# A change to a kernel

A Trainium2 kernel in raw Bass. Each change is traced through the code before it is run; then its result is given, and at the end why.

## The inputs

From the reference program:

~~~python
D_MODEL = 1024
BATCH = 1
SEQ = 2048
DEPTH = 1
DEC_BATCH = 8
DEC_SEQ = 1
PAST_LEN = 2048
PAGE_SIZE = 128
HEAD_DIM = 64
N_HEADS = 8
D_ATT = N_HEADS * HEAD_DIM
D_CONV = D_MODEL - D_ATT
D_MIX = D_ATT + D_CONV
DILATED_CFGS = ((128, 1), (512, 4), (2048, 16))
WIN_MAX = max(w for w, _ in DILATED_CFGS)
ATT_BLK = 128
CONV_W = 31
NUM_BUCKETS = 32
MAX_DISTANCE = WIN_MAX
N_GROUPS = 4
EXPERTS_PER_GROUP = 8
N_EXPERTS = N_GROUPS * EXPERTS_PER_GROUP
TOP_K = 2
D_EXPERT = 512
EXPERT_BLK = 128
EPS = 1e-6
NEG_INF = -1e30
D_IN = 3 * D_ATT + 2 * D_CONV
kernel_name = 'hybrid_dilated_attn_conformer_conv_hmoe_step'
_drawn_inputs = setup_inputs
def setup_inputs(seed: int = 0) -> dict:
    key = jax.random.key(seed)
    ks = jax.random.split(key, 26)
    nrm = lambda k, s, sc: jax.random.normal(k, s, jnp.float32) * sc
    D = D_MODEL
    return {
        'x_prompt': nrm(ks[0], (BATCH, SEQ, D), 1.0),
        'x_sample': nrm(ks[1], (DEC_BATCH, DEC_SEQ, D), 1.0),
        'cache_k': nrm(ks[2], (DEPTH, DEC_BATCH, WIN_MAX, N_HEADS, HEAD_DIM), 1.0),
        'cache_v': nrm(ks[3], (DEPTH, DEC_BATCH, WIN_MAX, N_HEADS, HEAD_DIM), 1.0),
        'state_conv': nrm(ks[4], (DEPTH, DEC_BATCH, CONV_W - 1, D_CONV), 0.5),
        'c_prompt': nrm(ks[5], (BATCH, D), 1.0),
        'c_sample': nrm(ks[6], (DEC_BATCH, D), 1.0),
        'rel_bias': nrm(ks[7], (NUM_BUCKETS, N_HEADS), 0.1),
        'w_ada': nrm(ks[8], (DEPTH, D, 6 * D), 0.5 * D ** -0.5),
        'b_ada': nrm(ks[9], (DEPTH, 6 * D), 0.01),
        'g_norm1': 1.0 + nrm(ks[10], (DEPTH, D), 0.01),
        'w_in': nrm(ks[11], (DEPTH, D, D_IN), D ** -0.5),
        'conv_w': nrm(ks[12], (DEPTH, CONV_W, D_CONV), CONV_W ** -0.5),
        'conv_b': nrm(ks[13], (DEPTH, D_CONV), 0.01),
        'ln_g': 1.0 + nrm(ks[14], (DEPTH, D_CONV), 0.01),
        'ln_b': nrm(ks[15], (DEPTH, D_CONV), 0.01),
        'w_out': nrm(ks[16], (DEPTH, D_MIX, D), D_MIX ** -0.5),
        'g_norm2': 1.0 + nrm(ks[17], (DEPTH, D), 0.01),
        'w_router_group': nrm(ks[18], (DEPTH, D, N_GROUPS), D ** -0.5),
        'b_router_group': nrm(ks[19], (DEPTH, N_GROUPS), 0.01),
        'w_router_expert': nrm(ks[20], (DEPTH, D, N_EXPERTS), D ** -0.5),
        'b_router_expert': nrm(ks[21], (DEPTH, N_EXPERTS), 0.01),
        'w_expert_gate': nrm(ks[22], (DEPTH, N_EXPERTS, D, D_EXPERT), D ** -0.5),
        'w_expert_up': nrm(ks[23], (DEPTH, N_EXPERTS, D, D_EXPERT), D ** -0.5),
        'w_expert_down': nrm(ks[24], (DEPTH, N_EXPERTS, D_EXPERT, D), D_EXPERT ** -0.5),
        'g_final': 1.0 + nrm(ks[25], (D,), 0.01),
    }
def setup_inputs(seed=0):
    import zlib
    import numpy as np
    out = dict(_drawn_inputs(seed))
    spreads = {}
    factors = {'rel_bias': 8.0,
     'b_ada': 3.798,
     'g_norm1': 5.799,
     'conv_b': 8.0,
     'ln_g': 8.0,
     'ln_b': 8.0,
     'g_norm2': 7.69,
     'b_router_group': 8.0,
     'b_router_expert': 15.304,
     'g_final': 32.063}
    for name, (base, spread) in spreads.items():
        noise = np.random.default_rng([zlib.crc32(name.encode()), seed]).standard_normal(out[name].shape)
        drawn = base * np.exp(spread * noise) if base else spread * noise
        out[name] = jnp.asarray(drawn.astype(out[name].dtype))
    for name, factor in factors.items():
        out[name] = (out[name] * factor).astype(out[name].dtype)
    return out
~~~

## The kernel

This version passes the check below. Parts that the changes do not touch are left out, as marked.

~~~python
from contextlib import ExitStack
import math
import numpy as np
import concourse.bass as bass
import concourse.mybir as mybir
from concourse.alu_op_type import AluOpType as ALU
F32 = mybir.dt.float32
F32R = mybir.dt.float32r
I32 = mybir.dt.int32
U32 = mybir.dt.uint32
ACT = mybir.ActivationFunctionType
AX = mybir.AxisListType
ds = bass.ds
P = 128
SEQ = 2048
DEC = 8
D = 1024
KD = D // P
HEADS = 8
DH = 64
DATT = HEADS * DH
DCONV = D - DATT
KC = DCONV // P
# ... lines 24 to 29 left out
GROUPS = 4
PER = 8
NEXP = GROUPS * PER
# ... lines 33 to 36 left out
TILES = SEQ // P
# ... lines 38 to 46 left out
MOD_FIRST = 2 * D // 512
def t5_bucket(dist):
    n = np.maximum(np.asarray(dist), 0)
    half = BUCKETS // 2
# ... lines 51 to 106 left out
def decoder_step(nc, t, const_at, stop_after=99):
    with ExitStack() as whole:
# ... lines 109 to 111 left out
        def const(name, rows=P):
            n, w = const_at[name]
            return K[0:rows, n:n + w]
# ... lines 115 to 137 left out
        with ExitStack() as both:
# ... lines 139 to 156 left out
            state["rows"] = [both.enter_context(nc.sbuf_tensor(f"O{n}", [P, DATT], F32)) for n in range(2)]
# ... lines 158 to 187 left out
    def sem(name):
        mine.append(nc.alloc_semaphore(name))
        return mine[-1]
# ... lines 191 to 202 left out
def setup_and_projection(nc, t, dr, const, K, const_at, state):
# ... lines 204 to 209 left out
    with ExitStack() as ctx:
        def sb(name, shape, dt=F32):
            return ctx.enter_context(nc.sbuf_tensor(name, shape, dt))
        def ps(name, shape):
            return ctx.enter_context(nc.psum_tensor(name, shape, F32))
        sem = stage_semaphores(nc, ctx)
# ... lines 216 to 220 left out
        SSQ, MS, RSTD, SSQD, MSD, RSTDD = (STATS[:, n:n + 1] for n in range(6))
# ... lines 222 to 243 left out
        ident_in, c_in, rb_in, band_in, b_in, g_in, taps_in = (sem(f"{x}_in") for x in ("ident", "c", "rb", "band", "ada_b", "g1", "taps"))
# ... lines 245 to 277 left out
        with nc.Block() as block:
            @block.sync
            def _(sp):
# ... lines 281 to 285 left out
                for s in range(ADA + 4 * CHUNKS):
# ... lines 287 to 293 left out
                    else:
                        n, ks = quarter(s)
# ... lines 296 to 391 left out
            def _(act):
# ... lines 393 to 398 left out
                nc.scalar.copy(CT[:], TP[:, :, 0:32]).then_inc(ct_ready, 1)
# ... lines 400 to 410 left out
                for b in range(3):
                    nc.scalar.copy(VE[b], PJ[0:HEADS, b, 0:VEC]).then_inc(vec_ready, 1)
                nc.scalar.copy(state["decbias"][:], PJ[0:DEC * HEADS, 3, 0:3 * P + 3]).then_inc(bias_taken, 1)
                def upper(s):
                    n, ks = quarter(s)
                    act.wait_ge(ring_in[s % 4], s // 4 * 16 + 16)
                    nc.scalar.copy(WH[:, n, ks], RING[:, s % 4]).then_inc(hi_ready, 1)
# ... lines 418 to 428 left out
                def take_turned(tile):
# ... lines 430 to 432 left out
                    for half in range(2):
                        ks = slice(half * KD // 2, (half + 1) * KD // 2)
                        nc.scalar.copy(HTH[:, ks], TP[:, ks]).then_inc(hth_ready, 1)
                def take_glu(tile):
# ... lines 437 to 441 left out
                    for c in range(KC):
                        nc.scalar.copy(GEXT[:, c, slot_of(tile, c)], GT[:, c]).then_inc(ext_ready, 1)
# ... lines 444 to 464 left out
                nc.scalar.copy(HT, TP[:, 0:2]).then_inc(ht_ready, 1)
                squares(0, P)
                act.wait_ge(taps_psum, 1)
                nc.scalar.copy(taps, GT[:, :, 0:TAPS + 1]).then_inc(taps_ready, 1)
                act.wait_ge(gain_ready, 1)
                nc.scalar.copy(SHIFT.rearrange("p (n q c) -> p n q c", n=2, q=4), picked_rows(0)).then_inc(shift_ready, 1)
# ... lines 471 to 492 left out
            def _(dve):
# ... lines 494 to 519 left out
                def lower_chunk(n, parts=range(4)):
                    for k in parts:
                        s = ADA + 4 * n + k
                        dve.wait_ge(hi_ready, s - ADA + 1)
                        ks = quarter(s)[1]
                        nc.vector.tensor_tensor(WL[:, n, ks], RING[:, s % 4], WH[:, n, ks], ALU.subtract).then_inc(lo_ready, 1)
# ... lines 526 to 532 left out
                def rest_of_turned(tile):
                    for half in range(2):
                        ks = slice(half * KD // 2, (half + 1) * KD // 2)
                        dve.wait_ge(hth_ready, 2 * tile + half + 1)
                        nc.vector.tensor_tensor(HTL[:, ks], TP[:, ks], HTH[:, ks], ALU.subtract).then_inc(htl_ready, 1)
# ... lines 538 to 541 left out
                def convolved(tile):
                    dve.wait_ge(ext_ready, KC * (tile + 1))
# ... lines 544 to 588 left out
            def _(pe):
# ... lines 590 to 592 left out
                    mm = nc.tensor.transpose(TP[:, k, 0:32], CN[:, k * P:(k + 1) * P], const("ident", 32)[:, 0:32])
# ... lines 594 to 615 left out
                    mm = nc.tensor.transpose(GT[:, c, 0:TAPS + 1], CW[:, c * P:(c + 1) * P], const("ident")[0:TAPS + 1, 0:TAPS + 1])
# ... lines 617 to 625 left out
                    mm = nc.tensor.transpose(TP[:, n], XQ[:, n], const("ident"))
# ... lines 627 to 649 left out
                        mm = nc.tensor.transpose(TP[:, k], H[:, k * P:(k + 1) * P], const("ident"))
                    mm.then_inc(h_turned, 1)
                def turn_glu(tile):
                    pe.wait_ge(glu_ready, tile + 1)
                    if tile:
                        pe.wait_ge(ext_ready, KC * tile)
# ... lines 656 to 659 left out
                        mm = nc.tensor.transpose(GT[:, c], SIG[:, c * P:(c + 1) * P], const("ident"))
# ... lines 661 to 707 left out
def prompt_attention(nc, t, dr, const, state):
# ... lines 709 to 737 left out
    def rounds(engine, body, spans=((0, 0), (1, 2), (3, 3), (4, 7), (8, 8), (9, 10), (11, 11))):
# ... lines 739 to 747 left out
    def wait(engine, signal, value):
        if not (isinstance(value, int) and value <= 0):
            engine.wait_ge(signal, value)
    with ExitStack() as ctx:
        def sb(name, shape, dt=F32):
            return ctx.enter_context(nc.sbuf_tensor(name, shape, dt))
        def ps(name, shape):
            return ctx.enter_context(nc.psum_tensor(name, shape, F32))
        sem = stage_semaphores(nc, ctx)
# ... lines 757 to 807 left out
        with nc.Block() as block:
            @block.sync
            def _(sp):
# ... lines 811 to 821 left out
                def free(g, signal, value):
                    wait(sp, signal, value)
# ... lines 824 to 867 left out
            def _(pool):
# ... lines 869 to 884 left out
                for at in range(BLOCKS - 4):
                    r, n1 = place(at)
                    store(Round(at // 4, at % 4, at // 4), branch(at), r, n1 * P)
                    if at == 30:
                        pool.wait_ge(conv_step, KC * CONV)
# ... lines 890 to 897 left out
                pool.wait_ge(conv_out, 16 * KC)
# ... lines 899 to 901 left out
            def _(dve):
                def convolve(first, last):
                    for x in range(first, min(last, KC * CONV)):
# ... lines 905 to 910 left out
                        elif j == 1:
                            wait(dve, conv_step, 2 * CONV * n)
# ... lines 913 to 926 left out
                def maxima(g):
                    b, wide = branch(g.at), keys(g.at) * P
                    ml = ML[g.q]
                    wait(dve, ml_out[g.q], 16 * g.first if g.fixed else g.step * 16)
                    for hh in range(2):
                        dve.wait_ge(s_done, g.count(0, 2, hh + 1))
                        wait(dve, exp_done, g.count(1, 2, hh + 1))
# ... lines 934 to 974 left out
            def _(act):
                def take_qk(g, back):
                    act.wait_ge(q_turned, g.count(back, 1, 1))
                    nc.scalar.copy(QT[(g.q - back) % 2][:], XP[:]).then_inc(qt_ready, 1)
                    act.wait_ge(k_turned, g.count(back, 1, 1))
                    nc.scalar.copy(KT[:, :, (g.q - back) % 4], TB[0][:]).then_inc(kt_ready, 1)
                def take_rows(g, back):
# ... lines 982 to 985 left out
                    elif g.fixed:
                        wait(act, o_out[n], 16 * ((g.at - back) // 2))
                    else:
                        act.wait_ge(o_out[n], g.step * 32 + 16 * ((g.q - back) // 2))
                    nc.scalar.copy(O[n][:], XP[:].rearrange("p a b -> p (a b)")).then_inc(o_taken, 1)
                def take_probs(g, back):
                    if keys(g.at - back) == 2:
                        for u in range(2):
                            act.wait_ge(wide_turned, g.among(True, back, 4, u + 1))
                            nc.scalar.copy(PTS[:, u], TB[u][:]).then_inc(wide_first, 1)
# ... lines 996 to 1009 left out
                def ahead(g):
# ... lines 1011 to 1013 left out
                    for n, at in enumerate((14, 34)):
                        if g == at:
                            if n:
                                act.wait_ge(conv_out, 16 * KC)
                            act.dma_start(QB[n], dr["dec"][0:1, 4 * n:4 * n + 4].to_broadcast([P, 4, DATT])).then_inc(dq_in[n], 16)
                    for x, at, products in ((0, 33, 0), (1, 35, 0), (2, 36, 0), (3, 40, 8), (4, 41, 8), (5, 42, 8), (6, 43, 8),
                                            (7, 47, 16), (8, 47, 16)):
                        if g == at:
                            if x < 2:
                                act.wait_ge(mx_done, 8 * (x + 1) * 4 * SEGMENT)
                            elif x == 2:
                                act.wait_ge(conv_out, 16 * KC)
                            else:
                                act.wait_ge(dec_products, products)
                            col, ks = (MOD_FIRST + x // 2) * 512, slice(x % 2 * KD // 2, (x % 2 + 1) * KD // 2)
                            act.dma_start(state["ada"][x], t["w_ada"][0].rearrange("(k p) n -> p k n", p=P)[:, ks, col:col + 512]).then_inc(state["ada_in"][x], 16)
# ... lines 1030 to 1054 left out
            def _(pe):
# ... lines 1056 to 1062 left out
                        mm = nc.tensor.transpose(XP[:, h], QN[q % 2][:, h * P:(h + 1) * P], const("ident"))
# ... lines 1064 to 1071 left out
                        mm = nc.tensor.transpose(TB[0][:, h], KN[q % 2][:, h * P:(h + 1) * P], const("ident"))
                    mm.then_inc(k_turned, 1)
                def scores(g):
# ... lines 1075 to 1077 left out
                    for hh in range(2):
                        wait(pe, nm_ready, g.count(1, 2, hh + 1))
# ... lines 1080 to 1094 left out
                        mm = nc.tensor.transpose(XP[:, h], OTS[:, h], const("ident"))
# ... lines 1096 to 1101 left out
                        mm = nc.tensor.transpose(TB[u % 2][:, n], PR[head // HH][:, head % HH, k * P:(k + 1) * P], const("ident"))
                    mm.then_inc(wide_turned if nk == 2 else narrow_turned, 1)
                def probs_taken(g, back, u):
                    if keys(g.at - back) == 1:
                        pe.wait_ge(narrow_taken, g.among(False, back, 2, u + 1))
                    elif u < 2:
# ... lines 1108 to 1110 left out
                def values(g, back, u):
                    nk, q = keys(g.at - back), (g.q - back) % 4
                    if u == 0:
                        step = (g.at - back) // 4 if g.fixed else None
                        pe.wait_ge(v_in[q], 16 * step + 16 if g.fixed else g.step * 16 + 16 * ((g.q - back) // 4 + 1))
                        wait(pe, ot_taken, g.count(back))
# ... lines 1117 to 1180 left out
def decode_mixers(nc, t, dr, const, const_at, state):
    TS = TAPS - 1
    KEYS = 3 * P
    BH = DEC * HEADS
    CV, SC, dv_in = state["dec_v"], state["dec_sums"], state["dec_in"][2]
    with ExitStack() as ctx:
        def sb(name, shape, dt=F32):
            return ctx.enter_context(nc.sbuf_tensor(name, shape, dt))
        def ps(name, shape):
            return ctx.enter_context(nc.psum_tensor(name, shape, F32))
        sem = stage_semaphores(nc, ctx)
# ... lines 1192 to 1210 left out
        STP, PTP, CP = ps("STP", [BH, 3, P]), ps("PTP", [P, 3, BH]), ps("CP", [DEC, DCONV])
        OD = [ps(f"OD{g}", [P, DATT]) for g in range(2)]
        SMALL = ps("SMALLD", [BH, HEADS])
        N0P, P8P, AT = SMALL[:, 0:1], SMALL[0:DEC], CP
        MP = [ps(f"MPD{p}", [P, P]) for p in range(2)]
# ... lines 1216 to 1222 left out
        with nc.Block() as block:
# ... lines 1224 to 1254 left out
            def _(act):
                def take_modulation(chunks):
                    for n in chunks:
                        act.wait_ge(mod_in_psum, n + 1)
                        nc.scalar.copy(MO[:, n], MP[n % 2][:]).then_inc(mod_ready, 1)
# ... lines 1260 to 1266 left out
                nc.scalar.copy(N0[:], N0P).then_inc(new_there, 1)
# ... lines 1268 to 1271 left out
                nc.scalar.copy(P8[:], P8P).then_inc(p8_ready, 1)
# ... lines 1273 to 1280 left out
            def _(dve):
# ... lines 1282 to 1313 left out
                nc.vector.tensor_tensor(CVN[:], CP[:], CVN[:], ALU.add).then_inc(cstep, 1)
# ... lines 1315 to 1337 left out
            def _(pe):
# ... lines 1339 to 1354 left out
                for n in range(3):
                    mm = nc.tensor.transpose(STP[:, n], SC[:, n], const("ident"))
# ... lines 1357 to 1362 left out
                for n in range(3):
                    mm = nc.tensor.transpose(PTP[:, n], SS[:, n * P:(n + 1) * P], const("ident")[0:BH, 0:BH])
# ... lines 1365 to 1368 left out
                for n in range(2):
                    mm = nc.tensor.matmul(CP[:], const("tapsum", 4 * TS)[:, n * DEC:(n + 1) * DEC], ST[:, n], start=n == 0, stop=n == 1)
# ... lines 1371 to 1384 left out
def output_projection_and_routing(nc, t, dr, const, const_at, state):
# ... lines 1386 to 1392 left out
    def there(tile, last=TILES):
        return not isinstance(tile, int) or 0 <= tile <= last
    def wait(engine, signal, value):
        if not (isinstance(value, int) and value <= 0):
            engine.wait_ge(signal, value)
    def rows_of(tile):
        return DEC if isinstance(tile, int) and tile == TILES else P
    def which_of(tile):
        return 1 if isinstance(tile, int) and tile == TILES else 0
    with ExitStack() as ctx:
        def sb(name, shape, dt=F32):
            return ctx.enter_context(nc.sbuf_tensor(name, shape, dt))
        def ps(name, shape):
            return ctx.enter_context(nc.psum_tensor(name, shape, F32))
        sem = stage_semaphores(nc, ctx)
        NR = GROUPS + NEXP
# ... lines 1409 to 1415 stand in the diff
        MIX = sb("MIX", [P, D])
        sb("MIX_PAD", [P, P // 4])
        MTH, MTL = sb("MT_H", [P, KD, P], F32R), sb("MT_L", [P, KD, P], F32R)
        HA = KD // 2
# ... lines 1420 to 1422 left out
        X2, SQ, SSQ, MS, RSTD, H2, H2T = sb("X2", [P, D]), sb("SQ3", [P, D]), sb("SSQ3", [P, 1]), sb("MS3", [P, 1]), sb("RSTD3", [P, 1]), sb("H2", [P, D]), sb("H2T", [P, KD, P])
        LOG, G8, GM, GI, GF, NG = sb("LOG", [P, NR]), sb("G8", [P, 8]), sb("GM", [P, 8]), sb("GI", [P, 8], U32), sb("GF", [P, 1]), sb("NG", [P, 1])
        GE, ZG, OG, LS, L8, V8, I8, I2 = (sb("GE", [P, GROUPS]), sb("ZG", [P, 1]), sb("OG", [P, GROUPS]), sb("LS", [P, GROUPS, PER]), sb("L8", [P, PER]),
# ... lines 1426 to 1432 left out
        BR = sb("BR", [P, NR])
        FULL, SMALL1, INDEX = (sb(x, [P, NEXP]) for x in ("FULLS", "SMALL1", "RUNINDEX"))
        SUMS = [sb(f"SUMS{n}", [P, 2, 2 * NEXP]) for n in range(2)]
        HEADS_ = sb("RUNHEADS", [P, NEXP + 1])
# ... lines 1437 to 1444 stand in the diff
        astep, exp_b, att_ready, conv_turned, bn_done, ln_rs, y_norm, th_ready = (
            sem("astep"), sem("exp_b"), sem("att_ready"), sem("conv_turned"), sem("bn_done"), sem("ln_rs"), sem("y_norm"), sem("th3_ready"))
        mix_turned, proj_done, x2_half, x2_ready, ssq_ready, rstd_half, rstd_ready, h2_half, h2_ready = (
            sem("mix_turned"), sem("proj_done"), sem("x2_half"), sem("x2_ready"), sem("ssq3_ready"), sem("rstd3_half"), sem("rstd3_ready"), sem("h2_half"), sem("h2_ready"))
        h2_turned, h2t_ready, logits_done, rstep, gmax_ready, group_exp, gap_ready, gap_exp, picked, rank_done, counted, slot_ready = (
            sem("h2_turned"), sem("h2t_ready"), sem("logits_done"), sem("rstep"), sem("gmax_ready"), sem("group_exp"), sem("gap_ready"), sem("gap_exp"), sem("picked"),
            sem("rank_done"), sem("counted"), sem("slot_ready"))
        att_half, cstep, w_done, kstep = sem("att_half"), sem("choose_step"), sem("w_done"), sem("rank_step")
# ... lines 1453 to 1455 left out
        with nc.Block() as block:
            @block.sync
            def _(sp):
# ... lines 1459 to 1467 left out
                def first_expert(name, n):
# ... lines 1469 to 1471 left out
                    for half in range(2):
                        ks = slice(half * KD // 2, half * KD // 2 + KD // 2)
                        sp.dma_start(dst[:, ks], w[:, ks]).then_inc(state["first_in"][n][half], 16)
                def round_(i):
# ... lines 1476 to 1480 left out
                    if there(i - 1):
                        sp.wait_ge(x2_ready, i * 16)
                        n = rows_of(i - 1)
                        sp.dma_start(dr["x2"][ds(behind, n)], X2[0:n]).then_inc(x2_out, 16)
                    if there(i + 2, TILES - 1):
                        wait(sp, conv_turned, taken)
# ... lines 1487 to 1493 left out
                    if there(i - 1):
                        sp.wait_ge(h2_ready, i)
                        n = rows_of(i - 1)
                        sp.dma_start(dr["h2"][ds(behind, n)], H2[0:n]).then_inc(h2_out, 16)
                    if there(i + 2, TILES - 1):
                        wait(sp, att_ready, taken)
# ... lines 1500 to 1506 stand in the diff
                        first_expert("w_expert_gate", 0)
                    if isinstance(i, int) and i == TILES - 1:
                        first_expert("w_expert_up", 1)
                load(0, 0)
# ... lines 1511 to 1516 left out
            def _(pool):
                pool.iota(state["token"][:], [[P, ALLT]], base=0, channel_multiplier=1).then_inc(preset, 1)
                pool.memset(CNT[:], 0.0).then_inc(preset, 1)
                pool.memset(G8[:], -3e38).then_inc(preset, 1)
# ... lines 1521 to 1526 stand in the diff
                    pool.wait_ge(ln_rs, i * 4 + 1)
                    wait(pool, y_norm, i)
                    pool.tensor_tensor(RS[:], VE[:], const("neghalf"), ALU.pow).then_inc(ln_rs, 1)
                    pool.wait_ge(ln_rs, i * 4 + 2)
# ... lines 1531 to 1548 left out
                def place(i, rows):
                    wait(pool, slot_out, i * 32)
# ... lines 1551 to 1555 left out
                    pool.tensor_copy(column("rank", i), R2[:, None, :]).then_inc(rank_kept, 1)
# ... lines 1557 to 1567 left out
                def round_(i):
                    if there(i - 1):
                        add_rows(i - 1, rows_of(i - 1))
                    if there(i - 3):
                        keep_weight(i - 3)
                    if there(i - 1):
                        scale(i - 1)
                    if there(i + 1, TILES - 1):
                        normalise(i + 1)
                    if there(i - 3):
                        place(i - 3, rows_of(i - 3))
                    if there(i - 2):
# ... lines 1580 to 1590 left out
            def _(act):
# ... lines 1592 to 1594 left out
                def take_att(i):
# ... lines 1596 to 1598 left out
                    nc.scalar.copy(MTH[:, 0:HA], TPS[:, 0:HA]).then_inc(att_hi, 1)
                def take_conv(i):
                    if isinstance(i, int) and i == DECT:
                        nc.scalar.copy(MTH[:, HA:], TPS[:, HA:]).then_inc(conv_hi, 1)
# ... lines 1603 to 1606 left out
                    for c in range(KC):
                        nc.scalar.activation(TH[:, c], TPS[:, HA + c], ACT.Tanh, scale=LNH[:, 0, c:c + 1], bias=LNH[:, 1, c:c + 1])
                        ins = nc.scalar.activation(YT[:, c], TPS[:, HA + c], ACT.Identity, scale=LN[:, 0, c:c + 1], bias=LN[:, 1, c:c + 1])
                    ins.then_inc(th_ready, 1)
                def take_swish(i):
                    act.wait_ge(swished, i + 1)
                    nc.scalar.copy(MTH[:, HA:], YT[:]).then_inc(conv_hi, 1)
                def upper(k):
                    act.wait_ge(wo_in[k // 2], 16)
                    nc.scalar.activation(WOH[:, k], WO[:, k], ACT.Copy, scale=1.0 if k < HA else 0.5).then_inc(w_hi_ready, 1)
                def squares(i, rows):
                    act.wait_ge(x2_ready, i * 16 + 16)
                    nc.scalar.activation(SQ[0:rows], X2[0:rows], ACT.Square, scale=D ** -0.5, accum_out=SSQ[0:rows]).then_inc(ssq_ready, 1)
# ... lines 1620 to 1625 stand in the diff
                    act.wait_ge(gap_ready, i + 1)
                    nc.scalar.activation(EV[:], DV[:], ACT.Exp).then_inc(gap_exp, 1)
                act.dma_start(CC[:], dr["conv"].rearrange("(c p) s -> p c s", p=P)[:, :, 0:P]).then_inc(cc_in, 16)
                with nc.allow_non_contiguous_dma(reason="a channel of the norm's gain and bias to each partition"):
                    act.dma_start(LN[:, 0], t["ln_g"].rearrange("o (c p) -> p (o c)", p=P)).then_inc(ln_in, 16)
                    act.dma_start(LN[:, 1], t["ln_b"].rearrange("o (c p) -> p (o c)", p=P)).then_inc(ln_in, 16)
                act.sem_inc(x2_out, 16)
                act.sem_inc(h2_out, 16)
                def conv_norm(i):
                    act.wait_ge(ln_rs, i * 4 + 4)
                    wait(act, mix_turned, i)
                    nc.scalar.activation(MIX[:, DATT:], CP[:].rearrange("p c t -> p (c t)"), ACT.Identity, scale=RS[:], bias=NMR[:]).then_inc(y_norm, 1)
                def round_(i):
                    if there(i - 1):
                        take_h2(i - 1)
                    if isinstance(i, int) and i == -1:
                        for k in range(HA):
# ... lines 1643 to 1648 stand in the diff
                            upper(k)
                    if there(i):
                        squares(i, rows_of(i))
                    if there(i + 1, TILES - 1):
                        take_swish(i + 1)
                    if there(i - 1):
                        route_exps(i - 1)
                    if there(i + 2, TILES - 1):
# ... lines 1657 to 1662 left out
            def _(dve):
# ... lines 1664 to 1687 left out
                def moments(i):
                    dve.wait_ge(conv_turned, i + 1)
                    nc.vector.bn_stats(BS[:], CP[:].rearrange("p c t -> p (c t)")).then_inc(bn_done, 1)
                    dve.wait_ge(bn_done, i * 2 + 1)
                    nc.vector.memset(PAUSE[:], 0.0)
                    nc.vector.bn_aggr(MV[:], BS[:]).then_inc(bn_done, 1)
                def att_rest(i):
                    dve.wait_ge(att_hi, i + 1)
                    nc.vector.tensor_tensor(MTL[:, 0:HA], TPS[:, 0:HA], MTH[:, 0:HA], ALU.subtract).then_inc(att_lo, 1)
                def swish(i):
                    if isinstance(i, int) and i == DECT:
                        return
                    dve.wait_ge(th_ready, i + 1)
                    stt(YT[:], TH[:], 1.0, YT[:], ALU.add, ALU.mult).then_inc(swished, 1)
                def conv_rest(i):
                    src = TPS[:, HA:] if isinstance(i, int) and i == DECT else YT[:]
# ... lines 1704 to 1708 left out
                def gated(i, rows, which):
                    dve.wait_ge(proj_done, i + 1)
                    dve.wait_ge(x2_out, i * 16 + 16)
                    wait(dve, h2_half, i)
                    nc.vector.tensor_tensor(X2[0:rows], OP[0:rows], GATE[0:rows, which], ALU.mult).then_inc(x2_half, 1)
# ... lines 1714 to 1716 left out
                def norm(i, rows, which):
                    dve.wait_ge(rstd_ready, i + 1)
                    dve.wait_ge(h2_out, i * 16 + 16)
                    wait(dve, h2_turned, i)
                    stt(H2[0:rows], X2[0:rows], RSTD[0:rows], GAIN[0:rows, which], ALU.mult, ALU.mult).then_inc(h2_half, 1)
                def take_logits(i):
                    dve.wait_ge(logits_done, i + 1)
                    wait(dve, rank_done, i)
                    if isinstance(i, int) and i == 0:
                        dve.wait_ge(bias_in, 32)
                    nc.vector.tensor_tensor(LOG[:], LP[:], BR[:], ALU.add).then_inc(logits_taken, 1)
                RST = 9
                def route(i):
# ... lines 1730 to 1735 left out
                    step(nc.vector.tensor_copy(G8[:, 0:GROUPS], LOG[:, 0:GROUPS]))
# ... lines 1737 to 1741 left out
                    step(nc.vector.tensor_scalar(OG[:], const("iota")[:, 0:GROUPS], GF[:], None, ALU.is_equal))
                    step(nc.vector.tensor_tensor(LS[:], LOG[:, GROUPS:].rearrange("p (g e) -> p g e", e=PER), OG[:, :, None].to_broadcast([P, GROUPS, PER]), ALU.mult))
# ... lines 1744 to 1749 left out
                def choose(i):
                    nc.vector.tensor_copy(I2[:], I8[:, 0:2]).then_inc(cstep, 1)
                    dve.wait_ge(cstep, i * 5 + 1)
                    wait(dve, expert_kept, i)
                    stt(EID[:], GF[:].to_broadcast([P, 2]), float(PER), I2[:], ALU.mult, ALU.add).then_inc(cstep, 1)
                    dve.wait_ge(cstep, i * 5 + 2)
                    nc.vector.tensor_tensor(OH[:], const("iota")[:, None, :].to_broadcast([P, 2, NEXP]), EID[:, :, None].to_broadcast([P, 2, NEXP]), ALU.is_equal).then_inc(cstep, 1)
                    dve.wait_ge(cstep, i * 5 + 3)
                    nc.vector.tensor_tensor(A[:], OH[:, 0], OH[:, 1], ALU.add).then_inc(picked, 1)
                def weigh(i):
                    dve.wait_ge(gap_exp, i + 1)
                    wait(dve, weight_kept, i)
# ... lines 1762 to 1766 left out
                def rank(i, rows):
                    dve.wait_ge(rank_done, i + 1)
                    nc.vector.tensor_tensor(CNT[0:rows], CNT[0:rows], A[0:rows], ALU.add).then_inc(counted, 1)
                    nc.vector.tensor_tensor(RSEL[:], OH[:], RP[:, None, :].to_broadcast([P, 2, NEXP]), ALU.mult).then_inc(kstep, 1)
                    dve.wait_ge(kstep, i * 2 + 1)
                    wait(dve, rank_kept, i)
                    nc.vector.tensor_reduce(R2[:], RSEL[:], AX.X, ALU.add).then_inc(kstep, 1)
                    dve.wait_ge(kstep, i * 2 + 2)
                    wait(dve, slot_copied, i)
                    stt(SLOT[:], EID[:], float(CAP), R2[:], ALU.mult, ALU.add).then_inc(slot_ready, 1)
                    dve.wait_ge(counted, i + 1)
# ... lines 1778 to 1810 left out
                    dve.wait_ge(table_ready, 1)
                def round_(i):
                    if there(i - 1):
                        gated(i - 1, rows_of(i - 1), which_of(i - 1))
                    if there(i - 3):
# ... lines 1816 to 1842 stand in the diff
                    if there(i + 1, TILES - 1):
                        branches(i + 1)
                    if there(i - 1):
                        shifted(i - 1, rows_of(i - 1), which_of(i - 1))
                    if there(i + 1, TILES - 1):
                        branch_shares(i + 1)
                        wait(dve, mix_turned, i + 1)
                        attended(i + 1)
                    if isinstance(i, int) and i == -1:
                        dve.wait_ge(ln_in, 32)
                        nc.vector.tensor_scalar(LNH[:], LN[:], 0.5, None, ALU.mult).then_inc(lnh_ready, 1)
# ... lines 1854 to 1857 left out
                nc.vector.tensor_copy(state["count"][:], NP_[:]).then_inc(count_ready, 1)
# ... lines 1859 to 1862 left out
            def _(pe):
                def turn_conv(i):
# ... lines 1865 to 1867 left out
                    for c in range(KC):
                        mm = nc.tensor.transpose(CP[:, c], CC[:, c], const("ident"))
                    mm.then_inc(conv_turned, 1)
                def turn_mix(i, dec=False):
# ... lines 1872 to 1882 left out
                    for k in range(KD):
                        mm = nc.tensor.transpose(TPS[:, k], MIX[:, k * P:(k + 1) * P], const("ident"))
                    mm.then_inc(mix_turned, 1)
                def project(i):
# ... lines 1887 to 1889 left out
                    def products(x, w, ks, start=False, stop=False):
                        for n in range(D // 512):
                            for k in ks:
                                mm = nc.tensor.matmul(OP[:, n * 512:(n + 1) * 512], x[:, k], w[:, k, n * 512:(n + 1) * 512],
                                                      start=start and k == ks[0], stop=stop and k == ks[-1])
                        return mm
                    for ks, hi, lo in ((range(HA), att_hi, att_lo), (range(HA, KD), conv_hi, conv_lo)):
                        pe.wait_ge(hi, i + 1)
# ... lines 1898 to 1903 stand in the diff
                            pe.wait_ge(w_lo_ready, ks[-1] + 1)
                        mm = products(MTH, WOL, ks, stop=ks[0] == HA)
                    mm.then_inc(proj_done, 1)
                def turn_h2(i):
                    pe.wait_ge(h2_ready, i + 1)
                    for k in range(KD):
                        mm = nc.tensor.transpose(HPS[:, k], H2[:, k * P:(k + 1) * P], const("ident"))
                    mm.then_inc(h2_turned, 1)
                def logits(i):
# ... lines 1913 to 1923 stand in the diff
                        pe.wait_ge(counted, i)
                        pe.wait_ge(kstep, i * 2)
                    nc.tensor.matmul(RP[:], const("before", rows), A[0:rows], start=True, stop=False)
                    nc.tensor.matmul(RP[:], const("ones"), CNT[:], start=False, stop=True).then_inc(rank_done, 1)
# ... lines 1928 to 1933 stand in the diff
                        ranks(i - 2, rows_of(i - 2))
                    if isinstance(i, int) and i == -1:
                        turn_mix(0)
                    if there(i + 2, TILES - 1):
                        turn_conv(i + 2)
                    if there(i + 1) and not (isinstance(i, int) and i == -1):
                        turn_mix(i + 1, dec=isinstance(i, int) and i + 1 == DECT)
                    if there(i - 1):
# ... lines 1942 to 1945 left out
                pe.wait_ge(kstep, ALLT * 2)
                nc.tensor.matmul(NP_[:], const("ones"), CNT[:], start=True, stop=True).then_inc(count_psum, 1)
def experts(nc, t, dr, const, state):
    T = SMALL_ROWS
    with ExitStack() as ctx:
        def sb(name, shape, dt=F32):
            return ctx.enter_context(nc.sbuf_tensor(name, shape, dt))
        def ps(name, shape):
            return ctx.enter_context(nc.psum_tensor(name, shape, F32))
        sem = stage_semaphores(nc, ctx)
# ... lines 1956 to 1959 left out
        S, G, GH, GL, Y = sb("SE", [P, DEXP]), sb("GE5", [P, DEXP]), sb("GH", [P, KF, P], F32R), sb("GL", [P, KF, P], F32R), sb("YE", [P, D])
# ... lines 1961 to 1967 left out
        XP, AP_, BP, GP, YP = ps("XP", [P, KD, P]), ps("AE", [P, DEXP]), ps("BE5", [P, DEXP]), [ps(f"GP{half}", [P, 2, P]) for half in range(2)], ps("YP", [P, D])
# ... lines 1969 to 1984 left out
        def destinations(dve):
# ... lines 1986 to 1995 left out
            then(nc.vector.scalar_tensor_tensor(out=state["dest"][:].rearrange("p t n -> p (t n)"), in0=BASE[:], scalar=float(T),
                                                in1=state["rank"][:].rearrange("p t n -> p (t n)"), op0=ALU.mult, op1=ALU.add))
# ... lines 1998 to 2011 left out
        with nc.Block() as block:
# ... lines 2013 to 2086 left out
            def _(act):
# ... lines 2088 to 2093 left out
                def take_x(b):
                    act.wait_ge(x_turned, b + 2)
                    nc.scalar.copy(XH[:], XP[:]).then_inc(xh_ready, 1)
                def upper(n, e):
                    for half in range(2):
                        act.wait_ge(come[n][half], e * 16 + 16)
                        cols = slice(half * HALF, half * HALF + HALF)
                        nc.scalar.copy(HI[n][:, cols], raw[n][:, cols]).then_inc(hi_ready[n], 1)
# ... lines 2102 to 2104 left out
                def take_small(n):
# ... lines 2106 to 2109 left out
                    nc.scalar.copy(XS[:], XPS).then_inc(sx_ready, 1)
                def small(e, n, meanwhile=None):
# ... lines 2112 to 2115 left out
                    nc.scalar.copy(GTS[:].rearrange("p k t -> p (k t)"), GPS).then_inc(sgt_ready, 1)
# ... lines 2117 to 2121 left out
                    nc.scalar.copy(YS[:], YPS).then_inc(sy_taken, 1)
# ... lines 2123 to 2126 left out
                def block_(b, n, split):
# ... lines 2128 to 2131 left out
                    for half in range(2):
                        act.wait_ge(g_turned, b * 2 + half + 3)
                        nc.scalar.copy(GH[:, half * 2:half * 2 + 2], GP[half][:]).then_inc(gh_ready, 1)
# ... lines 2135 to 2137 left out
                    for half in range(2):
                        act.wait_ge(y_done, b * 2 + half + 3)
                        nc.scalar.copy(Y[:, half * 512:half * 512 + 512], YP[:, half * 512:half * 512 + 512]).then_inc(y_taken, 1)
# ... lines 2141 to 2218 left out
            def _(pe):
                for s, n in ((x_turned, 1), (a_done, 1), (b_done, 1), (g_turned, 2), (y_done, 2), (sx_turned, 1)):
                    pe.sem_inc(s, n)
                def turn_x(ks):
                    for k in ks:
                        mm = nc.tensor.transpose(XP[:, k], XG[:, k * P:(k + 1) * P], const("ident"))
                    return mm
                def turn_g(half):
                    for n in range(2):
                        k = half * 2 + n
                        mm = nc.tensor.transpose(GP[half][:, n], G[:, k * P:(k + 1) * P], const("ident"))
# ... lines 2230 to 2254 left out
                        mm = nc.tensor.transpose(XPS[:, k], (XG0 if first else XGS)[:, k * P:(k + 1) * P], const("ident")[0:T, 0:T])
                    mm.then_inc(first_turned if first else sx_turned, 1)
                def turn_small_g(n):
                    pe.wait_ge(sg_ready, n + 1)
                    nc.tensor.transpose(GPS, GS[:], const("ident")).then_inc(sg_turned, 1)
# ... lines 2260 to 2341 left out
def combine_and_normalise(nc, t, dr, const, state):
    with ExitStack() as ctx:
        def sb(name, shape, dt=F32):
            return ctx.enter_context(nc.sbuf_tensor(name, shape, dt))
        def ps(name, shape):
            return ctx.enter_context(nc.psum_tensor(name, shape, F32))
        sem = stage_semaphores(nc, ctx)
# ... lines 2349 to 2356 left out
        SSQ, MS, RSTD = sb("SSQ6", [P, 2]), sb("MS6", [P, 2]), sb("RSTD6", [P, 2])
# ... lines 2358 to 2363 left out
        def rows_of(n):
            return DEC if ORDER[n] == DECT else P
# ... lines 2366 to 2372 left out
        with nc.Block() as block:
            @block.sync
            def _(sp):
                def store(n):
                    sp.wait_ge(out_ready, n + 1)
                    dst = t["y_sample"] if ORDER[n] == DECT else t["y_prompt"][ORDER[n] * P:ORDER[n] * P + P]
                    sp.dma_start(dst, OUT[0:rows_of(n), n % OUTS]).then_inc(out_out[n % OUTS], 16)
                def load(n):
                    dst, come = x_of(n)
                    sp.dma_start(dst, dr["x2"][ORDER[n] * P:ORDER[n] * P + rows_of(n)]).then_inc(come, 16)
# ... lines 2383 to 2393 left out
            def _(pool):
                def fetch(n):
                    if n >= DEEP:
                        pool.wait_ge(summed, n + 1 - DEEP)
                    for which, (y, come) in enumerate(((Y1, y1_in), (Y2, y2_in))):
                        rows = state["dest"][0:rows_of(n), ORDER[n], which:which + 1]
                        pool.indirect_dma_start(y[0:rows_of(n), n % DEEP], None, dr["y"], bass.IndirectOffsetOnAxis(ap=rows, axis=0)).then_inc(come[n % DEEP], 16)
# ... lines 2401 to 2504 left out
~~~

## The check

Each version is built for the chip and then run in the instruction-level simulator with its race detector on. The run must end, and the outputs must be finite and agree with the reference within bounds. A version can fail by a data race, a semaphore race, a deadlock, NaN or inf, wrong values, a read of memory that it has not written, or a refusal by the build. The simulator fills memory that was never written with NaN and refuses most reads of bytes that still belong to an earlier tile.

## Change 1, to the kernel above

~~~diff
--- before.py
+++ after.py
@@ -1409,7 +1409,7 @@
         WO = state["wide"][:].rearrange("p (k n) -> p k n", n=D)
         WOH, WOL = sb("WO_H", [P, KD, D], F32R), sb("WO_L", [P, KD, D], F32R)
         GATE, GAIN, SHIFT, G2 = sb("GATE2", [P, 2, D]), sb("GAIN2", [P, 2, D]), sb("SHIFT2", [P, 2, D]), sb("G2", [P, D])
-        LN, LNH, WR = sb("LN", [P, 2, KC]), sb("LNH", [P, 2, KC]), sb("WR", [P, KD, NR])
+        LN, LNH, WR = sb("LN", [P, 2, KC]), sb("LNH", [P, 2, KC]), sb("WR", [P, KD, P // 2])
         NB, ST, CC = sb("NB", [P, 3, DATT]), sb("STAT", [P, 3, 2 * HEADS]), sb("CC", [P, KC, P])
         BM, BE, BW, BT, BD, BRC = (sb("BM", [P, HEADS]), sb("BE", [P, 3, HEADS]), sb("BW", [P, 3, HEADS]), sb("BT", [P, 3, HEADS]), sb("BD", [P, HEADS]), sb("BRC", [P, HEADS]))
         BS, MV, VE, RS, YT, TH = sb("BS3", [P, 6]), sb("MV3", [P, 2]), sb("VE3", [P, 1]), sb("RS3", [P, 1]), sb("YT3", [P, KC, P]), sb("TH3", [P, KC, P])
@@ -1437,8 +1437,10 @@
         table_step, table_ready = sem("table_step"), sem("table_ready")
         norows_set, norows_out = sem("norows_set"), sem("norows_out")
         tok_ready = sem("tok_ready")
-        CP, TPS, HPS, OP, SMALL = ps("CP3", [P, KC, P]), ps("TPS3", [P, KD, P]), ps("HPS3", [P, KD, P]), ps("OP3", [P, D]), ps("SMALL", [P, NR + 2 * NEXP])
-        LP, RP, NP_ = SMALL[:, 0:NR], SMALL[:, NR:NR + NEXP], SMALL[:, NR + NEXP:]
+        FOLD, LTS = sb("FOLD", [P, NR]), sb("LTS", [P, P])
+        CP, TPS, HPS, OP, SMALL = ps("CP3", [P, KC, P]), ps("TPS3", [P, KD, P]), ps("HPS3", [P, KD, P]), ps("OP3", [P, D]), ps("SMALL", [P, P + NR + 2 * NEXP])
+        LTP, LP, RP, NP_ = SMALL[:, 0:P], SMALL[:, P:P + NR], SMALL[:, P + NR:P + NR + NEXP], SMALL[:, P + NR + NEXP:]
+        parts_done, parts_taken = sem("logit_parts_done"), sem("logit_parts_taken")
         weights_in, mods_in, gain_ready, preset = sem("w3_in"), sem("mods3_in"), sem("gain3_ready"), sem("preset")
         ln_in, bias_in = sem("ln3_in"), sem("router_bias_in")
         br_in, cc_in = sem("br_in"), sem("cc_in")
@@ -1500,7 +1502,7 @@
                         load(i + 2, ahead)
                     if isinstance(i, int) and i == -1:
                         sp.dma_start(WR[:, :, 0:GROUPS], t["w_router_group"][0].rearrange("(k p) n -> p k n", p=P)).then_inc(weights_in, 16)
-                        sp.dma_start(WR[:, :, GROUPS:], t["w_router_expert"][0].rearrange("(k p) n -> p k n", p=P)).then_inc(weights_in, 16)
+                        sp.dma_start(WR[:, :, GROUPS:NR], t["w_router_expert"][0].rearrange("(k p) n -> p k n", p=P)).then_inc(weights_in, 16)
                         sp.dma_start(BR[:, 0:GROUPS], t["b_router_group"].to_broadcast([P, GROUPS])).then_inc(bias_in, 16)
                         sp.dma_start(BR[:, GROUPS:], t["b_router_expert"].to_broadcast([P, NEXP])).then_inc(bias_in, 16)
                     if isinstance(i, int) and i == TILES - 2:
@@ -1521,6 +1523,8 @@
                 pool.memset(NOROWS[:], 0.0).then_inc(norows_set, 1)
                 for n in range(2):
                     pool.memset(SUMS[n][:], 0.0).then_inc(preset, 1)
+                pool.memset(WR[:, :, NR:], 0.0).then_inc(preset, 1)
+                pool.tensor_tensor(FOLD[:], const("ident")[:, 0:NR], const("ident")[:, P // 2:P // 2 + NR], ALU.add).then_inc(preset, 1)
                 def normalise(i):
                     pool.wait_ge(bn_done, i * 2 + 2)
                     pool.tensor_tensor(VE[:], MV[:, 1:2], const("eps"), ALU.add).then_inc(ln_rs, 1)
@@ -1620,6 +1624,10 @@
                 def take_h2(i):
                     act.wait_ge(h2_turned, i + 1)
                     nc.scalar.copy(H2T[:], HPS[:]).then_inc(h2t_ready, 1)
+                def take_parts(i):
+                    act.wait_ge(parts_done, i + 1)
+                    wait(act, logits_done, i)
+                    nc.scalar.copy(LTS[:], LTP).then_inc(parts_taken, 1)
                 def route_exps(i):
                     act.wait_ge(gmax_ready, i + 1)
                     nc.scalar.activation(GE[:], LOG[:, 0:GROUPS], ACT.Exp, bias=NG[:], scale=1.0, accum_out=ZG[:]).then_inc(group_exp, 1)
@@ -1643,6 +1651,9 @@
                             upper(k)
                     if there(i + 1):
                         take_att(i + 1)
+                    if there(i - 1):
+                        take_parts(i - 1)
+                    if there(i + 1):
                         take_conv(i + 1)
                     if isinstance(i, int) and i == -1:
                         for k in range(HA, KD):
@@ -1816,27 +1827,29 @@
                         weigh(i - 3)
                     if there(i):
                         att_rest(i)
+                    if there(i - 3):
+                        rank(i - 3, rows_of(i - 3))
+                    if there(i + 1, TILES - 1) and not (isinstance(i, int) and i < 0):
+                        moments(i + 1)
+                    if there(i):
+                        swish(i)
                     if there(i - 2):
                         take_logits(i - 2)
                         route(i - 2)
-                    if there(i):
-                        swish(i)
-                    if there(i - 3):
-                        rank(i - 3, rows_of(i - 3))
-                    if there(i - 2):
-                        choose(i - 2)
                     if isinstance(i, int) and i == 0:
                         for k in range(HA, KD):
                             lower(k)
                     if there(i):
                         conv_rest(i)
+                    if there(i - 2):
+                        choose(i - 2)
                     if isinstance(i, int) and i == 0:
                         dve.wait_ge(mods_in, 16 * 7)
                         stt(GAIN[:, 0], GAIN[:, 0], 1.0, G2[:], ALU.add, ALU.mult).then_inc(gain_ready, 1)
                         stt(GAIN[0:DEC, 1], GAIN[0:DEC, 1], 1.0, G2[0:DEC], ALU.add, ALU.mult).then_inc(gain_ready, 1)
                         dve.wait_ge(gain_ready, 2)
-                        dve.wait_ge(preset, 5)
-                    if there(i + 1, TILES - 1):
+                        dve.wait_ge(preset, 7)
+                    if isinstance(i, int) and i < 0:
                         moments(i + 1)
                     if there(i - 1):
                         norm(i - 1, rows_of(i - 1), which_of(i - 1))
@@ -1898,6 +1911,8 @@
                         if first:
                             pe.wait_ge(w_hi_ready, ks[-1] + 1)
                         products(MTH, WOH, ks, start=ks[0] == 0)
+                        if ks[0] == 0 and there(i - 2):
+                            fold(i - 2)
                         pe.wait_ge(lo, i + 1)
                         products(MTL, WOH, ks)
                         if first:
@@ -1913,11 +1928,17 @@
                     pe.wait_ge(h2t_ready, i + 1)
                     if isinstance(i, int) and i == 0:
                         pe.wait_ge(weights_in, 32)
+                        pe.wait_ge(preset, 7)
+                    wait(pe, parts_taken, i)
+                    for k in range(KD):
+                        half = k % 2 * (P // 2)
+                        mm = nc.tensor.matmul(LTP[half:half + P // 2], WR[:, k], H2T[:, k], start=k < 2, stop=k >= KD - 2)
+                    mm.then_inc(parts_done, 1)
+                def fold(i):
+                    pe.wait_ge(parts_taken, i + 1)
                     wait(pe, logits_taken, i)
                     wait(pe, kstep, i * 2 - 2)
-                    for k in range(KD):
-                        mm = nc.tensor.matmul(LP[:], H2T[:, k], WR[:, k], start=k == 0, stop=k == KD - 1)
-                    mm.then_inc(logits_done, 1)
+                    nc.tensor.matmul(LP, LTS[:], FOLD[:], start=True, stop=True).then_inc(logits_done, 1)
                 def ranks(i, rows):
                     pe.wait_ge(picked, i + 1)
                     if not (isinstance(i, int) and i == 0):
@@ -1928,6 +1949,8 @@
                 def round_(i):
                     if there(i):
                         project(i)
+                    elif there(i - 2):
+                        fold(i - 2)
                     if there(i - 1):
                         turn_h2(i - 1)
                     if there(i - 2):
~~~

### Trace

1. The diff, hunk by hunk.
- Hunk 1: `WR` widens from [128, 8, 36] to [128, 8, 64].
- Hunk 2: new SBUF `FOLD` [128, 36] and `LTS` [128, 128]. PSUM `SMALL` becomes 128+36+64 = 228 columns: `LTP` 0:128, `LP` 128:164, `RP` 164:196, `NP_` 196:228. New semaphores `parts_done`, `parts_taken`.
- Hunk 3: the expert-weight DMA writes `WR[:, :, 4:36]`.
- Hunk 4: pool zeroes `WR[:, :, 36:]` and builds `FOLD`, two more `preset` increments.
- Hunks 5 and 6: ACT `take_parts` copies `LTP` to `LTS`, called as `take_parts(i - 1)` between `take_att(i + 1)` and `take_conv(i + 1)`.
- Hunk 7: the DVE round is reordered, with `rank` and `moments` earlier and `choose` later; the `preset` wait becomes 7.
- Hunks 8 to 10: PE `logits` writes two partition halves of `LTP`; `fold(i - 2)` is called inside `project(i)`, or alone when tile i is absent.

2. Space and counts. `SMALL` is 228·4 = 912 bytes, under one 2 KiB bank, so `LTP`, `LP`, `RP` and `NP_` lie in one bank. SBUF grows by 896+144+512 bytes per partition. The `preset` increments printed are iota, `CNT`, `G8`, two `SUMS` (5, the old constant), plus two, which gives 7 and matches both new waits.

3. Values. For k even the output is partitions 0:64, for k odd 64:128; `lhsT` is `WR[:, k]` [128, 64] and `rhs` is `H2T[:, k]` [128, 128]. `start=k < 2` opens each half. The Trainium skill (PSUM — Partial Sum Buffer) states that a first matmul clears bits only on the quadrants it writes, so k=1 (quadrants 2, 3) leaves the group of k=0 intact. `fold` computes `LTS.T @ FOLD`, where FOLD[p, n] is 1 at p = n and p = 64+n, which adds the two halves. Rows 36:64 of each half are zero products, from the memset behind `pe.wait_ge(preset, 7)`. `FOLD` is covered by the same wait, since `fold(0)` follows `logits(0)` through `parts_taken`. All 128 partitions of `LTP` are written before the copy. The arithmetic matches the old logits.

4. `LTP` and `LTS` as bytes. `logits(j)` waits `parts_taken >= j` before overwriting `LTP`; `take_parts(j)` waits `parts_done >= j+1` and `logits_done >= j` before overwriting `LTS`; `fold(j)` waits `parts_taken >= j+1`. For j = 0, 7 and 16 each wait names the previous use.

5. The bank as a whole. The same PSUM page states that two engines on one bank and quadrant collide even at disjoint columns, reads against reads included. The call of `logits` is in lines left out (1942 to 1945, under `if there(i - 1):`); the waits fit `logits(i - 1)` last in PE round i. Within the rounds the accesses to `SMALL` are then:
- PE round i: `fold(i-2)` writes `LP`, `ranks(i-2)` writes `RP`, `logits(i-1)` writes `LTP`.
- ACT round i: `take_parts(i-1)` reads `LTP`.
- DVE round i: `rank(i-3)` reads `RP`, `take_logits(i-2)` reads `LP`.

6. PE writes against DVE reads. `fold(i-2)` waits `kstep >= 2(i-2)-2 = 2i-6`, which is rank(i-4) complete, and `logits_taken >= i-2`. Can `rank(i-3)` read `RP` while `fold(i-2)` writes `LP`? The old `logits(j)` in PE round j+1 had `kstep >= 2j-2`, which is rank(j-2), run in DVE round j+1. If the DVE round index is aligned with PE's, `fold(j)` in round j+2 meets rank(j-1) in DVE round j+2, which this wait does not cover. The alignment needs a test.

7. Alignment test. ACT round i runs `take_att(i+1)` and `take_conv(i+1)`. DVE round i runs `att_rest(i)`, `swish(i)` and `moments(i+1)`, while ACT round i runs `take_swish(i+1)`, so ACT round i pairs with DVE round i+1. PE round i runs `project(i)`, which needs `att_lo >= i+1` from DVE round i. PE `ranks(i-2)` waits `picked >= i-1`, from `choose(i-2)` in DVE round i. So PE round i and DVE round i share an index, and DVE round i consumes `rank_done >= i-2` from PE round i-1.

8. Trip i = 3. PE: `pe.wait_ge(att_hi, 4)`, products of `MTH` and `WOH`, then `fold(1)` with `parts_taken >= 2`, `logits_taken >= 1`, `kstep >= 0`. DVE round 3: `gated(2)`, `weigh(0)`, `att_rest(3)`, then `rank(0)`, whose read of `RP` waits only `rank_done >= 1` from PE round 2. `fold(1)` is issued before `pe.wait_ge(lo, i + 1)`, and `att_lo` is raised before `rank(0)` in any case. The later `take_logits(1)` waits for `fold(1)` but comes after `rank(0)`. Does `parts_taken >= 2` carry an order from `rank(0)`? ACT round 2 runs `take_h2(1)`, `take_att(3)`, `take_parts(1)`. Their waits are `h2_turned`, the left-out wait of `take_att`, `parts_done >= 2` and `logits_done >= 1`, all raised by PE round 2 as far as printed. PE round 2 precedes `ranks(0)`'s consumer: it cannot wait on `rank(0)` after `ranks(0)` through any printed line, as `logits(1)` has no `kstep` wait. In the other direction, `rank(0)` follows `att_rest(3)`, which waits `att_hi >= 4` from `take_att(3)`, ahead of `take_parts(1)`. No printed wait orders `fold(1)` (PE write) and `rank(0)` (DVE read) in bank `SMALL`, all four quadrants.

9. Further pairs in trip 3. `take_parts(1)` (ACT read of `LTP`) follows `take_att(3)`; `rank(0)` also follows `take_att(3)` by one DVE instruction. Neither waits for the other, so an ACT read and a DVE read of one bank start close together. `logits(1)`, last in PE round 2, against `rank(0)`: `rank(0)` follows `att_hi >= 4`, which stems from `turn_mix(3)`, issued before `logits(1)`; `logits(1)` waits on `take_h2(1)`, just ahead of `take_att(3)` on ACT. That pair is unordered as well. In the old order `take_logits(i-2)` stood before `rank(i-3)` and its `logits_done` wait kept the `RP` read behind the logits matmuls; the reorder removes that. Trip 8 repeats this with `fold(6)` (`kstep >= 10`, rank(4)) against `rank(5)`; trip 18 with `fold(16)` (`kstep >= 30`) against `rank(15)`, which raises 31 and 32.

10. Deadlock. DVE round i `take_logits(i-2)` needs `fold(i-2)`, which needs `att_hi`, `parts_taken`, `gated(i-1)` ahead of it in the same DVE round, and DVE round i-1 items: no cycle. `moments(i+1)` needs `turn_conv(i+1)` from PE round i-1. `logits(i-2)` needs `take_h2(i-2)`, first in ACT round i-1. `take_conv(i)` follows `take_parts(i-2)` and feeds `swish(i)`, all forward. `choose` after `conv_rest` delays `ranks`. For i < 0, `moments(i + 1)` loses its `there` guard; the first DVE round index is in left-out lines. With i = -1 it is `moments(0)` as before.

11. Other moved reads. `rank(i-3)` still precedes `choose(i-2)`, which rewrites `OH`, `EID` and `A`; `rank` ends on waits for `kstep` and `counted`, and its `slot_ready` instruction is now further from `choose`. `ranks(i-2)` keeps `kstep >= 2(i-2)`, covering the `RP` bytes.

12. Weighing. Values, first writes, space and progress hold on the printed lines, and byte-level orders close. The fault is at bank level: from trip 3 on, the `RP` read in `rank` is unordered with `logits`, `take_parts` and `fold` in the single bank of `SMALL`. The missing order holds on every schedule; whether it is reported depends on the detector tracking banks and not only bytes, which the Trainium skill does not say. The forecast is a PSUM bank conflict reported as a data race.

Verdict before the run: it fails with a data race (chance of passing: 36 in 100).

### Result

The version failed with a data race.

~~~text
PsumBankConflict: PSUM bank conflict (core 0): DVE READ(SMALL) and the earlier PE WRITE(SMALL) both use PSUM bank 7, partitions 0-31, and nothing orders them: the earlier instruction is PE instruction #5172 and engine DVE is only synchronized with PE instructions through #5165.
Prior Instruction I-12280 :  PE Matmult out=[dt.float32@SMALL_set:[[228, 64], [1, 128]]] in=[dt.float32@H2T_set+768:[[1024, 128], [1, 128]], dt.float32@WR_set+384:[[512, 128], [1, 64]]] start_tensor_calc=False stop_tensor_calc=True tile_size=(128, 64) tile_position=(0, 0) 
Current Instruction I-11455 : DVE TensorTensor out=[dt.float32@RSEL_set:[[64, 128], [1, 64]]] in=[dt.float32@OH_set:[[64, 128], [1, 64]], dt.float32@SMALL_set+164:[[228, 128], [0, 2], [1, 32]]] op=AluOpType.mult  update:S[rank_step]++1
~~~

## Trying a fix

Step 9 names this pair: `rank` on DVE reads `RP` in bank 7, while the earlier PE #5172 of `logits` writes `LTP`; DVE knows only #5165. `LTP` must leave that bank, which also frees `take_parts`; step 8's `fold` must wait for `rank`.

~~~diff
--- before.py
+++ after.py
@@ -1439,6 +1439,6 @@
         tok_ready = sem("tok_ready")
         FOLD, LTS = sb("FOLD", [P, NR]), sb("LTS", [P, P])
-        CP, TPS, HPS, OP, SMALL = ps("CP3", [P, KC, P]), ps("TPS3", [P, KD, P]), ps("HPS3", [P, KD, P]), ps("OP3", [P, D]), ps("SMALL", [P, P + NR + 2 * NEXP])
-        LTP, LP, RP, NP_ = SMALL[:, 0:P], SMALL[:, P:P + NR], SMALL[:, P + NR:P + NR + NEXP], SMALL[:, P + NR + NEXP:]
+        CP, TPS, HPS, OP, SMALL = ps("CP3", [P, KC, P]), ps("TPS3", [P, KD, P]), ps("HPS3", [P, KD, P]), ps("OP3", [P, D]), ps("SMALL", [P, NR + 2 * NEXP])
+        LTP, LP, RP, NP_ = HPS[:, 0], SMALL[:, 0:NR], SMALL[:, NR:NR + NEXP], SMALL[:, NR + NEXP:]
         parts_done, parts_taken = sem("logit_parts_done"), sem("logit_parts_taken")
         weights_in, mods_in, gain_ready, preset = sem("w3_in"), sem("mods3_in"), sem("gain3_ready"), sem("preset")
@@ -1938,5 +1938,5 @@
                     pe.wait_ge(parts_taken, i + 1)
                     wait(pe, logits_taken, i)
-                    wait(pe, kstep, i * 2 - 2)
+                    wait(pe, kstep, i * 2)
                     nc.tensor.matmul(LP, LTS[:], FOLD[:], start=True, stop=True).then_inc(logits_done, 1)
                 def ranks(i, rows):
~~~

`logits` writes `HPS[:, 0]` only after `h2t_ready`, and the next `turn_h2` follows the `parts_taken` wait of `fold`, so `HPS` needs no new wait. `kstep >= 2j` puts `fold(j)` after `rank(j - 1)`, whose inputs come from PE round j + 1 and `take_att`, so no cycle shows. The banks stay at eight. The left-out end of `route`, before the moved `choose`, is the main risk; a pass is likely. Chance of passing: 80 in 100.

The patched version passed the check.

The run confirms that the patched version passes; it was not run on a chip. The patch cures the fault and keeps the split logits, the fold and the reordered round. `fold` gives up its overlap with `rank`. `kstep >= 2j - 1` would already cover the `RP` read, since the second increment marks the reduction of `RSEL`. Moving `LTP` was a choice and not a must: waits that order `logits` and `take_parts` with `rank` could also have cured the pairs in bank 7 (not run). That `HPS` needs no new wait rests in part on the place of the `logits` call, which is in left-out lines. No run tested either hunk alone.

## Why change 1 failed

The rule, from the Trainium skill (PSUM — Partial Sum Buffer): two engines on one bank and quadrant must be ordered, even at disjoint columns. By that page an overlap on a chip raises `PSUM_COLLISION` and corrupts reads (not run).

In the original kernel `take_logits(i - 2)` stood before `rank(i - 3)`, and its `logits_done` wait covered the logits matmuls. After the change `rank(i - 3)` has only `rank_done` and earlier waits of its queue before it, and `logits(i - 2)`, issued after `ranks(i - 3)`, can still be writing `LTP` in the same bank.

The trace in hindsight. Step 9 decided it, and it holds: it named `logits` against `rank` and the lost `logits_done` wait. Steps 6 and 8 led with `fold` against `rank`, which the message does not report; that pair is unordered in the printed code (failure not run), and the patched version closes it with `kstep` at `i * 2`. Step 5 inferred the place of the `logits` call from left-out lines, and step 8 leaned on the left-out wait of `take_att`; both stay likely. The message settles the doubt of step 12: the detector tracks banks and partitions.

To carry over. When a change reorders an engine's round or adds a slice to a one-bank PSUM tensor, list every access to that bank per engine and find the wait or chain of waits that orders each cross-engine pair that shares a quadrant, including waits that were inherited from an instruction that used to stand earlier on the same queue.
